# A change to a kernel

A Trainium2 kernel in Tile. Each change is traced through the code before it is run; then its result is given, and at the end why.

## The inputs

From the reference program:

~~~python
D_MODEL = 1024
BATCH = 1
SEQ = 256
DEPTH = 2
MEM_LEN = 256
HEAD_DIM = 64
N_SB_HEADS = 8
N_FOX_HEADS = 8
N_MEM_HEADS = 4
MEM_HEAD_DIM = 128
SB_W = N_SB_HEADS * HEAD_DIM
FOX_W = N_FOX_HEADS * HEAD_DIM
MEM_W = N_MEM_HEADS * MEM_HEAD_DIM
N_BRANCH = 3
IN_W = 3 * SB_W + 3 * FOX_W + N_FOX_HEADS + MEM_W
D_FF = ((8 * D_MODEL // 3 + 127) // 128) * 128
Q_BLOCK = 128
RMS_EPS = 1e-6
N_A_LAYERS = DEPTH // 2
N_B_LAYERS = DEPTH - N_A_LAYERS
CONV_WIDTH = 3
D_FF_2 = 2816
N_HEADS = 8
QK_NOPE_DIM = 128
QK_ROPE_DIM = 64
V_HEAD_DIM = 128
Q_LORA_RANK = 512
KV_LORA_RANK = 256
ROPE_THETA = 10000.0
_drawn_inputs = setup_inputs
def setup_inputs(seed=0):
    out = dict(first_inputs(seed))
    for name, value in second_inputs(seed + 1).items():
        if name != "x":
            out[name + "_2"] = value
    return out
def setup_inputs(seed=0):
    import zlib
    import numpy as np
    out = dict(_drawn_inputs(seed))
    spreads = {}
    factors = {'mem_norm_g': 4.584,
     'b_gate': 5.597,
     'a_mix_norm_2': 3.342,
     'b_mix_norm_2': 8.0,
     'b_q_norm_2': 8.0,
     'kv_in_norm_2': 8.0,
     'kv_norm_2': 8.0,
     'ffn_norm_2': 5.321,
     'final_norm_2': 2.793}
    for name, (base, spread) in spreads.items():
        noise = np.random.default_rng([zlib.crc32(name.encode()), seed]).standard_normal(out[name].shape)
        drawn = base * np.exp(spread * noise) if base else spread * noise
        out[name] = __import__('jax').numpy.asarray(drawn.astype(out[name].dtype))
    for name, factor in factors.items():
        out[name] = (out[name] * factor).astype(out[name].dtype)
    return out
~~~

## The kernel

This version passes the check below. Parts that the changes do not touch are left out, as marked.

~~~python
# ... lines 1 to 5 stand in the diff
from concourse import mybir
F32 = mybir.dt.float32
F32R = mybir.dt.float32r
AF = mybir.ActivationFunctionType
ALU = mybir.AluOpType
AX = mybir.AxisListType
PSUM = bass.MemoryType.PSUM
DRAM = bass.MemoryType.DRAM
P = 128
D = 1024
S = 256
NT = 2
KD = D // P
DFF = 2816
KF = DFF // P
DEPTH = 2
EPS = 1e-6
NEG = -1.0e30
def _by_k(w):
    return w.reshape(w.shape[0] // P, P, w.shape[1])
# ... lines 26 to 48 left out
def _gains(I):
    rows = []
    for l in range(DEPTH):
        rows += [I["ffn1_pre_g"][l], I["ffn1_post_g"][l], I["mix_pre_g"][l], I["mix_post_g"][l],
                 I["ffn2_pre_g"][l], I["ffn2_post_g"][l]]
    rows += [I["mem_norm_g"], I["a_mix_norm_2"][0], I["ffn_norm_2"][0], I["ffn_norm_2"][1], I["final_norm_2"]]
    rows.append(np.concatenate([I["b_q_norm_2"][0], I["kv_norm_2"], np.zeros(256, np.float32)]))
    return np.stack(rows)
# ... lines 57 to 59 left out
def _per_partition(I):
    cols = [I["a_conv_2"][0].reshape(3, 8, P).transpose(2, 1, 0).reshape(P, 24)]
    for l in range(DEPTH):
        cols.append(I["ffn_conv_2"][l].reshape(3, 44, P).transpose(2, 1, 0).reshape(P, 132))
    bf = np.zeros((P, DEPTH), np.float32)
    bf[:8] = I["b_forget"].T
    cols.append(bf)
    cols += [g.reshape(KD, P).T for g in (I["kv_in_norm_2"], I["b_mix_norm_2"][0])]
    return np.ascontiguousarray(np.concatenate(cols, axis=1))
PP_ACONV, PP_FCONV, PP_BF, PP_KV, PP_Q, PP_N = 0, 24, 288, 290, 298, 306
def _consts():
    i = np.arange(P)
    after = (i[:, None] > i[None, :])
# ... lines 73 to 80 left out
C_AFTER, C_ONES, C_STRICT, C_CMASK, C_COS, C_SIN, C_N = 0, 128, 256, 384, 512, 576, 640
class Act:
    def __init__(self, prog, nk):
        n = -(-nk // 4)
        self.hi = [prog.t4(F32R, "acth") for _ in range(n)]
        self.lo = [prog.t4(F32R, "actl") for _ in range(n)]
    def h(self, k, ts=slice(0, S)):
        return self.hi[k // 4][:, k % 4, ts]
    def l(self, k, ts=slice(0, S)):
        return self.lo[k // 4][:, k % 4, ts]
    def part(self, k, n, t):
        ts = slice(t * P, t * P + P)
        return [x[k // 4][:, k % 4:k % 4 + n, ts] for x in (self.hi, self.lo)]
    def blocks(self, k, n):
        return [x[k // 4][:, k % 4:k % 4 + n] for x in (self.hi, self.lo)]
class Task:
    def __init__(self, gen, due):
        self.gen, self.due, self.alive = gen, due, True
class Program:
    NW = 8
    NB4 = 18
    NB2 = 13
    NR = 5
# ... lines 104 to 116 stand in the diff
        self.nc, self.tc, self.stop = nc, tc, stop
        self.sources = {}
        pool = lambda name, **kw: ctx.enter_context(tc.tile_pool(name=name, bufs=1, **kw))
        self.cp, self.wp, self.ap_, self.sp = pool("const"), pool("w"), pool("act"), pool("work")
        self.pm, self.pz, self.pt = [pool(n, space=PSUM) for n in ("pmm", "pz", "ptr")]
        self.dp = pool("dram", space=DRAM)
        self.now, self.tasks, self.inside, self.scales = 0.0, [], False, []
    def spawn(self, gen, delay=0):
        t = Task(gen, self.now + delay)
        self.tasks.append(t)
        self.pump()
        return t
    def step(self, t):
        self.inside = True
        try:
            t.due = max(self.now, t.due) + next(t.gen)
        except StopIteration:
            t.alive = False
            self.tasks.remove(t)
# ... lines 136 to 151 left out
    def join(self, *tasks):
        self.until(lambda: not any(t is not None and t.alive for t in tasks))
    def following(self, task, gen):
        yield from self.wait(task)
        yield from gen
    def wait(self, *tasks):
        while any(t.alive for t in tasks):
            yield 400
# ... lines 160 to 163 left out
    def col(self, n, name):
        return self.sp.tile([P, n], F32, tag="col", bufs=16, name=name)
# ... lines 166 to 176 left out
    def take(self, src, i, parts=1):
        nc, w = self.nc, src.shape[2]
        raw = self.wp.tile([P, 1032], F32, tag="raw", bufs=self.NR, name="raw")
        hi = self.wp.tile([P, 1032], F32R, tag="hi", bufs=self.NW, name="hi")
        lo = self.wp.tile([P, 1032], F32R, tag="lo", bufs=self.NW, name="lo")
        for a in range(0, w, w // parts):
            cs = slice(a, a + w // parts)
            nc.sync.dma_start(out=raw[:, cs], in_=src[i][:, cs])
            self.last_hi = nc.scalar.copy(out=hi[:, cs], in_=raw[:, cs])
            nc.vector.tensor_tensor(out=lo[:, cs], in0=raw[:, cs], in1=hi[:, cs].bitcast(F32), op=ALU.subtract)
        return hi, lo
    def take_gained(self, src, i, gains, w):
        nc = self.nc
        raw = self.wp.tile([P, 1032], F32, tag="raw", bufs=self.NR, name="raw")
        hi = self.wp.tile([P, 1032], F32R, tag="hi", bufs=self.NW, name="hi")
        lo = self.wp.tile([P, 1032], F32R, tag="lo", bufs=self.NW, name="lo")
        n = w * len(gains)
        nc.sync.dma_start(out=raw[:, :n], in_=src[i][:, :n])
        for j, g in enumerate(gains):
            cs = slice(j * w, j * w + w)
            nc.scalar.mul(out=hi[:, cs], in_=raw[:, cs], mul=g)
            nc.vector.scalar_tensor_tensor(out=lo[:, cs], in0=raw[:, cs], scalar=g, in1=hi[:, cs].bitcast(F32),
                                           op0=ALU.mult, op1=ALU.subtract)
        return hi, lo
    def gain(self, name, half=False):
        g = self.sp.tile([P, D], F32, tag="gain", bufs=self.NG, name="gain")
        self.nc.sync.dma_start(out=g, in_=self.gains[GAIN[name]].partition_broadcast(P))
        if half:
            self.nc.gpsimd.tensor_scalar(out=g, in0=g, scalar1=0.5, scalar2=1.0, op0=ALU.mult, op1=ALU.mult)
        return g
    def mm_a(self, outs, x, k, t, hi, lo, first, last):
        nc = self.nc
        ts = slice(t * P, t * P + P)
        for ps, cs in outs:
            nc.tensor.matmul(ps, x.h(k, ts), hi[:, cs], start=first, stop=False)
            nc.tensor.matmul(ps, x.h(k, ts), lo[:, cs], start=False, stop=False)
        for ps, cs in outs:
            nc.tensor.matmul(ps, x.l(k, ts), hi[:, cs], start=False, stop=last)
        self.tick(sum(3 * ps.shape[1] / 2.4 for ps, _ in outs))
    def mm_b(self, ps, x, hi, lo, nk, base=0):
        nc = self.nc
        for k in range(nk):
            c = slice(base + k * P, base + k * P + P)
            nc.tensor.matmul(ps, hi[:, c], x.h(k), start=k == 0, stop=False)
            nc.tensor.matmul(ps, hi[:, c], x.l(k), start=False, stop=False)
            nc.tensor.matmul(ps, lo[:, c], x.h(k), start=False, stop=k == nk - 1)
            self.tick(3 * S / 2.4)
    def cols_b(self, src, blocks, x, nk, per, evac):
        ps = chunk = None
        for b in blocks:
            if b % per == 0:
                chunk = self.take(src, b // per)
            if b % 2 == 0:
                ps = self.mm_bank().rearrange("p (a q) -> p a q", q=S)
            self.mm_b(ps[:, b % 2], x, *chunk, nk, base=(b % per) * nk * P)
            if b % 2:
                evac(b - 1, ps)
    def rows_a(self, chunks, outs, x, done, head=0, tail=0, ready=(None, None)):
        nk = len(chunks)
        held = []
        ready = list(ready)
        def run(t, part):
            self.join(ready[t])
            for k, c in part:
                self.mm_a(outs[t], x, k, t, *c, first=k == 0, last=k == nk - 1)
        for k in range(nk):
            held.append((k, chunks[k]()))
            if k < head:
                run(0, held[-1:])
                if k == min(head, nk) - 1:
                    if head < nk:
                        run(1, held)
                        held = []
            elif k < nk - tail:
# ... lines 251 to 253 left out
        if head >= nk:
# ... lines 255 to 258 left out
        for t in range(NT):
            self.join(ready[t])
# ... lines 261 to 265 left out
    def whole(self, src, nk, per=1, parts=1, gains=None):
        kept = {}
        def one(k):
            if k % per == 0:
                g = gains and [self.pp[:, gains + j:gains + j + 1] for j in range(k, min(k + per, nk))]
# ... lines 271 to 274 left out
    def banks(self, n, w=512):
        ps = [[self.mm_bank(f"acc{t}{a}")[:, :w] for a in range(n)] for t in range(NT)]
        return ps, [[(p, slice(w * a, w * a + w)) for a, p in enumerate(ps[t])] for t in range(NT)]
    def split(self, dst, src, lo_engine=None):
        self.nc.scalar.copy(out=dst[0], in_=src)
        (lo_engine or self.nc.vector).tensor_tensor(out=dst[1], in0=src, in1=dst[0].bitcast(F32), op=ALU.subtract)
    def transposed(self, *parts):
        ps, w = self.tr_bank(), 0
        for n in parts:
            for c in range(n.shape[1] // P):
                self.nc.tensor.transpose(ps[:, w * P:w * P + P], n[:, c * P:c * P + P], self.ident)
                w += 1
        self.tick(w * 107)
        return ps[:, :w * P].rearrange("p (c q) -> p c q", q=P)
    def transpose_split(self, n, dst):
        self.split(dst, self.transposed(n))
    def rstd(self, sums):
        nc = self.nc
        v, r = self.col(1, "v"), self.col(1, "r")
# ... lines 294 to 299 left out
    def mean_sq(self, src, scale):
        junk = self.sp.tile([P, 512], mybir.dt.bfloat16, tag="junk", bufs=1, name="junk")
        ss = self.col(1, "ss")
# ... lines 303 to 308 left out
    def scaled(self, src, r, g):
        n = self.nrm(src.shape[1])
        self.nc.vector.scalar_tensor_tensor(out=n, in0=src, scalar=r, in1=g, op0=ALU.mult, op1=ALU.mult)
        return n
    def gained(self, ps, g):
        n = self.nrm().rearrange("p (c q) -> p c q", q=P)
        self.nc.vector.tensor_tensor(out=n, in0=ps, in1=g.unsqueeze(2).broadcast_to((P, 4, P)), op=ALU.mult)
        return n
    def pre_gain(self, t, g, x, r, delay):
        h = self.h[t]
        ns = []
        for a in range(2):
            cs = slice(a * 512, a * 512 + 512)
            ns.append(self.nrm())
            self.nc.vector.tensor_tensor(out=ns[a], in0=h[:, cs], in1=g[:, cs], op=ALU.mult)
        yield delay
        for a in range(2):
            self.transpose_split(ns[a], x.part(4 * a, 4, t))
        if r is not None:
            self.nc.gpsimd.tensor_copy(out=r[:, t:t + 1], in_=self.row_rstd(h))
    def pre_norm(self, t, g, x, delay, h=None):
        h = self.h[t] if h is None else h
        r = self.row_rstd(h)
        ns = [self.scaled(h[:, a * 512:a * 512 + 512], r, g[:, a * 512:a * 512 + 512]) for a in range(2)]
        yield delay
        for a in range(2):
            self.transpose_split(ns[a], x.part(4 * a, 4, t))
    def residual(self, t, ps, post):
        nc, h = self.nc, self.h[t]
        if post is not None:
            r = self.rstd([self.mean_sq(p, 1.0 / math.sqrt(D)) for p in ps])
        for a in range(2):
            cs = slice(a * 512, a * 512 + 512)
            if post is None:
                nc.vector.tensor_tensor(out=h[:, cs], in0=ps[a], in1=h[:, cs], op=ALU.add)
                continue
            y = self.sp.tile([P, 512], F32, tag="y", bufs=2, name="y")
            nc.vector.scalar_tensor_tensor(out=y, in0=ps[a], scalar=r, in1=post[:, cs], op0=ALU.mult, op1=ALU.mult)
            nc.vector.tensor_tensor(out=h[:, cs], in0=h[:, cs], in1=y, op=ALU.add)
    def row_scales(self):
        return self.sp.tile([P, NT], F32, tag="rows", bufs=2, name="rows")
    def across(self, r, ready):
        rb = self.sp.tile([P, S], F32, tag="rb", bufs=1, name="rb")
        def make():
            nc = self.nc
            yield from self.wait(*ready, *self.scales)
            self.scales = []
            ds = []
            for t in range(NT):
                d = self.sp.tile([P, P], F32, tag="diag", bufs=2, name="diag")
                nc.vector.tensor_scalar(out=d, in0=self.ident, scalar1=r[:, t:t + 1], scalar2=None, op0=ALU.mult)
                ds.append(d)
            yield self.DELAY["across"]
            ps = self.tr_bank()
            for t in range(NT):
                nc.tensor.matmul(ps[:, t * P:t * P + P], self.ones32, ds[t], start=True, stop=True)
            nc.vector.tensor_copy(out=rb, in_=ps[:, :S])
        return rb, self.spawn(make())
    def both(self, rb):
        return rb.unsqueeze(1).broadcast_to((P, 2, S))
    def out_proj(self, src, nk, x, post, nxt, tail=None, before={}, head=0, ready=(None, None)):
        ps, outs = self.banks(2)
        tasks = []
        tail = self.TAIL if tail is None else tail
        def then(t):
            self.residual(t, ps[t], post)
            yield from nxt(t)
        chunks = self.whole(src, nk)
        def chunk(k):
            self.join(*before.get(k, ()))
            return chunks[k]()
        self.rows_a([lambda k=k: chunk(k) for k in range(nk)], outs, x, lambda t: tasks.append(self.spawn(then(t))), tail=tail, head=head, ready=ready)
        return tasks
    def ffn(self, name, gw, uw, dw, l, x, r, ready, mid, nxt, early=None):
        nc = self.nc
        cols = lambda I, a, b: [I[gw][l][:, a:b], I[uw][l][:, a:b]]
        head = self.weights(f"{name}_gu0", KD, 1024, lambda I: _side_by_side(cols(I, 0, 512)))
        src = self.weights(f"{name}_gu", 2 * (KF - 4), 1024, lambda I: _woven(cols(I, 512, DFF)))
        dsrc = self.weights(f"{name}_dn", KF, D, lambda I: _by_k(I[dw][l]))
        hT = Act(self, KF)
        ps, outs = self.banks(2)
        def first(t):
# ... lines 391 to 393 left out
            nc.vector.scalar_tensor_tensor(out=a, in0=u, scalar=r[:, t:t + 1], in1=sg, op0=ALU.mult, op1=ALU.mult)
            yield self.DELAY["first"]
            self.transpose_split(a, hT.part(0, 4, t))
        rb, made = self.across(r, ready)
        self.rows_a(self.whole(head, KD, parts=2 if early else 1), outs, x, lambda t: self.spawn(first(t)), head=early or KD, ready=ready)
        rb = self.both(rb)
        self.join(made)
        for c in range(4, KF):
# ... lines 402 to 405 left out
            nc.vector.tensor_tensor(out=gu, in0=bank, in1=rb, op=ALU.mult)
            nc.scalar.activation(out=gu[:, 0], in_=gu[:, 0], func=AF.Silu)
            nc.vector.tensor_tensor(out=gu[:, 0], in0=gu[:, 0], in1=gu[:, 1], op=ALU.mult)
            self.split([d[:, 0] for d in hT.blocks(c, 1)], gu[:, 0])
        return self.out_proj(dsrc, KF, hT, mid(), nxt, head=self.OHEAD)
    def softmax(self, z, nh, nk, scale):
        nc = self.nc
        m, sums = self.col(nh, "m"), self.col(nh, "sums")
        p = self.t2(name="p", shape=(nh, nk))
        nc.vector.tensor_reduce(out=m, in_=z, axis=AX.X, op=ALU.max, negate=True)
        if scale != 1.0:
            nc.vector.tensor_scalar(out=m, in0=m, scalar1=scale, scalar2=None, op0=ALU.mult)
# ... lines 418 to 421 left out
    def weighted(self, kind, p, sums, nh, nk, v, d, dst):
        nc = self.nc
        r = self.col(nh, "rinv")
        nc.vector.reciprocal(out=r, in_=sums)
        nc.vector.tensor_tensor(out=p, in0=p, in1=r.unsqueeze(2).broadcast_to((P, nh, nk)), op=ALU.mult)
        yield self.DELAY[f"{kind}_norm"]
        pT = self.t2(name="pT", shape=(nh, nk // P, P))
        nc.scalar.copy(out=pT.rearrange("p h a q -> p (h a) q"), in_=self.transposed(p.rearrange("p h k -> p (h k)")))
        yield self.DELAY[f"{kind}_pT"]
        ps = self.tr_bank().rearrange("p (c q) -> p c q", q=P)
# ... lines 432 to 436 left out
        self.split(dst, ps[:, :nh // n])
    def keep_before(self, x, engine):
        x = x.rearrange("p (j q) -> p j q", q=P)
        engine.tensor_tensor(out=x, in0=x, in1=self.strict.unsqueeze(1).broadcast_to((P, 4, P)), op=ALU.mult)
    def pair_scores(self, zs, lhs, rhs, n):
        for i in range(n):
            for e in range(2):
                self.nc.tensor.matmul(zs[e][:, i], lhs(slice(64 * e, 64 * e + 64), i), rhs(slice(64 * e, 64 * e + 64), i),
                                      start=True, stop=True)
        self.tick(900)
    def stick_breaking(self, q, k, v, x):
        nc = self.nc
        lbs, hls = {}, {}
        def scores(a, b):
            zs = [self.z_bank() for _ in range(2)]
            self.pair_scores([z.rearrange("p (j q) -> p j q", q=P) for z in zs],
                             lambda rows, j: k[rows, j, a * P:a * P + P], lambda rows, j: q[rows, j, b * P:b * P + P], 4)
            for e, z in enumerate(zs):
# ... lines 455 to 459 left out
                nc.vector.scalar_tensor_tensor(out=lb, in0=z, scalar=0.0, in1=lb, op0=ALU.min, op1=ALU.subtract)
                nc.vector.tensor_tensor(out=z, in0=lb, in1=z, op=ALU.subtract)
                if a == b:
                    self.keep_before(z, nc.vector)
                self.split(hl, z)
# ... lines 465 to 477 left out
        for step, delay in ((lambda: scores(1, 1), "sb_z"), (lambda: scores(0, 1), "sb_ln"), (lambda: sums(1, 1), "sb_cum"),
                            (lambda: sums(0, 1), "sb_next"), (lambda: scores(0, 0), "sb_last"), (lambda: sums(0, 0), "sb_w")):
            step()
            yield self.DELAY[delay]
        for e in range(2):
# ... lines 483 to 491 left out
            self.split(x.blocks(2 * e, 2), ps)
    def decay(self, f, bias, got):
        nc = self.nc
        b8 = self.pp[:8, bias:bias + 1]
# ... lines 496 to 500 left out
        nc.vector.tensor_tensor_scan(out=c, data0=m, data1=sp, initial=0.0, op0=ALU.add, op1=ALU.subtract)
# ... lines 502 to 506 left out
        yield self.DELAY["decay"]
        cq = self.sp.tile([P, NT, 8], F32, tag="cq", bufs=1, name="cq")
        tr = self.tr_bank()
        for t in range(NT):
            nc.tensor.transpose(tr[:, t * 8:t * 8 + 8], c[:, t * P:t * P + P], self.ident[:8, :8])
# ... lines 512 to 514 left out
        for i in range(2):
            nc.gpsimd.tensor_tensor(out=c0[:, 4 * i:4 * i + 4], in0=ck[i][:, :, :P], in1=cm, op=ALU.subtract)
            nc.gpsimd.tensor_tensor(out=ck[i][:, :, P:], in0=ck[i][:, :, P:], in1=cm, op=ALU.subtract)
        got += [cq, ck, c0]
    def forgetting(self, q, k, v, decay, x, before):
        yield from self.wait(*before)
        tasks = []
        for t in range(NT):
            nh, n = 4 // (t + 1), (t + 1) * P
            for j0 in range(0, 4, nh):
                zs = [self.z_bank().rearrange("p (h k) -> p h k", k=n) for _ in range(2)]
                self.pair_scores(zs, lambda rows, i: q[rows, j0 + i, t * P:t * P + P], lambda rows, i: k[rows, j0 + i, :n], nh)
                tasks += [self.spawn(self.forgetting_unit(zs[e], t, e, j0, nh, v, decay, x)) for e in range(2)]
                yield self.DELAY["fox_gap"]
        yield from self.wait(*tasks)
    def forgetting_unit(self, z, t, e, j0, nh, v, decay, x):
# ... lines 531 to 534 left out
        for i in range(nh):
            h = h0 + i
            key = c0[:, h] if t == 0 else ck[h // 4][:, h % 4]
            nc.vector.scalar_tensor_tensor(out=z[:, i], in0=z[:, i], scalar=cq[:, t, h:h + 1], in1=key,
                                           op0=ALU.add, op1=ALU.subtract)
        p, sums = self.softmax(z, nh, n, 1.0)
        yield self.DELAY["fox_p"]
        yield from self.weighted("fox", p, sums, nh, n, lambda a, i: v[:, a, (h0 + i) * 64:(h0 + i) * 64 + 64], 64, x.part(h0 // 2, nh // 2, t))
    def memory_attention(self, q, k, v, x, before):
        yield from self.wait(*before)
        tasks = []
        for t in range(NT):
            for h0 in range(0, 4, 2):
                tasks.append(self.spawn(self.memory_unit(t, h0, q, k, v, x)))
                yield self.DELAY["mem_gap"]
        yield from self.wait(*tasks)
    def memory_unit(self, t, h0, q, k, v, x):
# ... lines 552 to 558 left out
        yield self.DELAY["mem_p"]
        yield from self.weighted("att", p, sums, 2, S, lambda a, i: v[:, a, (h0 + i) * P:(h0 + i) * P + P], P, x.part(h0, 2, t))
    def to_sbuf(self, dst, scale=None):
        def evac(b, ps):
            if scale is None:
                self.nc.vector.tensor_copy(out=dst[:, b:b + 2], in_=ps)
            else:
                self.nc.scalar.mul(out=dst[:, b:b + 2], in_=ps, mul=scale)
        return evac
    def memory_norm(self):
        x, g = Act(self, KD), self.gain("mem")
        def one(t):
            m = self.t4(name="memrow", shape=(D,))
            self.nc.sync.dma_start(out=m, in_=self.mem[t * P:t * P + P, :])
            yield from self.pre_norm(t, g, x, self.DELAY["mem_norm"], h=m)
        tasks = [self.spawn(one(0))]
        return x, tasks + [self.spawn(self.following(tasks[0], one(1)))]
    def memory_kv(self, l, x, ready):
# ... lines 577 to 581 left out
        self.join(*ready)
        self.cols_b(ksrc, range(4), x, KD, 1, self.to_sbuf(k))
        ps, outs = self.banks(1)
        self.rows_a(self.whole(vsrc, KD, 2), outs, x, lambda t: nc.scalar.copy(out=v[:, t], in_=ps[t][0]))
        return k, v
    def spill(self, a):
        d = self.dp.tile(list(a.shape), F32, tag="kv", bufs=2, name="kv")
# ... lines 589 to 594 left out
    def mixer(self, l, x, r, ready, mem, post, nxt):
        nc = self.nc
        part = lambda n: self.weights(f"in_{n}{l}", 4, 1024, lambda I: _by_col(_w_in(I, l)[n]))
# ... lines 598 to 609 left out
        ps = [[self.mm_bank("v"), self.mm_bank("v"), self.z_bank()] for _ in range(NT)]
        outs = [[(p[:, :344], slice(344 * a, 344 * a + 344)) for a, p in enumerate(ps[t])] for t in range(NT)]
        ft = []
        def done(t):
            rt = r[:, t:t + 1]
            nc.scalar.mul(out=vs[:, t, :344], in_=ps[t][0][:, :344], mul=rt)
            nc.scalar.mul(out=vs[:, t, 344:], in_=ps[t][1][:, :168], mul=rt)
            for dst, src in ((vf[:, t, :176], ps[t][1][:, 168:344]), (vf[:, t, 176:], ps[t][2][:, :336]), (fs[:, t], ps[t][2][:, 336:344])):
                nc.vector.tensor_scalar(out=dst, in0=src, scalar1=rt, scalar2=None, op0=ALU.mult)
            if t:
                ft.append(self.spawn(turn()))
        def turn():
            yield self.DELAY["f"]
            tr = self.tr_bank()
            for t in range(NT):
                nc.tensor.transpose(tr[:8, t * P:t * P + P], fs[:, t], self.ident)
# ... lines 626 to 628 left out
            yield from self.decay(f, PP_BF + l, decay)
        decay, self.mem_exps = [], 0
        rb, made = self.across(r, ready)
        self.rows_a(self.whole(src_v, KD), outs, x, done, ready=ready, head=KD)
        self.join(made)
        self.tc.keep_in_program_order(nc.scalar.preload_act_table_set("natural_log_exp_and_others"))
        def proj(n, scale=1.0):
            dst = self.t4(name=n)
            def evac(b, ps):
                nc.vector.scalar_tensor_tensor(out=dst[:, b:b + 2], in0=ps, scalar=scale, in1=self.both(rb), op0=ALU.mult, op1=ALU.mult)
            self.cols_b(part(n), range(4), x, KD, 1, evac)
# ... lines 640 to 642 left out
        tasks = [self.spawn(self.stick_breaking(qs, ks, vs, o[0]))]
        qf, kf = proj("qf", 0.125), proj("kf")
        tasks.append(self.spawn(self.forgetting(qf, kf, vf, decay, o[1], [ft[0], tasks[0]])))
        qm = proj("qm")
        tasks.append(self.spawn(self.memory_attention(qm, mk, mv, o[2], [tasks[1]])))
        halves = [slice(0, 512), slice(512, D)]
        gates = [[self.t4(name="gate", shape=(D,)) for _ in range(NT)] for _ in range(3)]
        for i in range(3):
# ... lines 651 to 653 left out
            def gate(t):
                for a, cs in enumerate(halves):
                    nc.vector.scalar_tensor_tensor(out=gates[i][t][:, cs], in0=ps[t][a], scalar=r[:, t:t + 1], in1=b[:, cs],
                                                   op0=ALU.mult, op1=ALU.add)
            self.rows_a(self.whole(src_g[i], KD), outs, x, gate, head=KD)
        self.until(lambda: self.mem_exps == 4)
        with self.tc.issue_after(self.last_exp.ins):
            for i in range(3):
                for t in range(NT):
                    nc.scalar.activation(out=gates[i][t], in_=gates[i][t], func=AF.Sigmoid)
        merged = Act(self, KD)
        made = []
        def merge(t):
            m = gates[0][t]
            yield self.DELAY["merge"]
            for a, cs in enumerate(halves):
                self.transpose_split(m[:, cs], merged.part(4 * a, 4, t))
        for i in range(3):
            self.join(tasks[i])
            ps, outs = self.banks(2)
            def branch(t):
                for a, cs in enumerate(halves):
                    y = gates[i][t][:, cs]
                    nc.vector.tensor_tensor(out=y, in0=ps[t][a], in1=y, op=ALU.mult)
                    if i:
                        (nc.gpsimd if i == 1 else nc.vector).tensor_tensor(out=gates[0][t][:, cs], in0=gates[0][t][:, cs], in1=y, op=ALU.add)
                if i == 2:
                    made.append(self.spawn(merge(t)))
# ... lines 682 to 688 stand in the diff
                                                op0=ALU.mult, op1=ALU.add)
    def conv3(self, *a):
        self.conv3_last(*a)
        self.conv3_rest(*a)
    def conv_mixer(self, x, r, ready, nxt):
        nc = self.nc
        cols = lambda I, a, b: [I["a_w_in_2"][0][:, D * i + a:D * i + b] for i in (1, 2, 0)]
        head = self.weights("a_in0", KD, 768, lambda I: _side_by_side(cols(I, 0, 256)))
        src = self.weights("a_in", 18, 1024, lambda I: _woven(cols(I, 256, D)))
        dsrc = self.weights("a_out", KD, D, lambda I: _by_k(I["a_w_out_2"][0]))
        y = Act(self, KD)
        ps = [[self.mm_bank("ca"), self.mm_bank("cb")[:, :S]] for _ in range(NT)]
        outs = [[(p[0], slice(0, 512)), (p[1], slice(512, 768))] for p in ps]
        rows = []
        def first(t):
            cc, p, b = [self.t2(name=n)[:, :S] for n in ("cc", "cp", "cb")]
            nc.scalar.mul(out=cc, in_=ps[t][0][:, :S], mul=r[:, t:t + 1])
            nc.vector.scalar_tensor_tensor(out=p, in0=ps[t][0][:, S:], scalar=r[:, t:t + 1], in1=cc, op0=ALU.mult, op1=ALU.mult)
            nc.scalar.mul(out=b, in_=ps[t][1], mul=r[:, t:t + 1])
            rows.append((p, b))
            if t:
                self.spawn(second(), self.DELAY["conv0"])
        def finish(c, p, b):
            z = self.t2(name="cz")[:, :S]
            self.conv3(z, p, PP_ACONV + 3 * c)
            nc.vector.tensor_tensor(out=z, in0=b, in1=z, op=ALU.mult)
            return z
        def second():
            for c in range(2):
                s = slice(c * P, c * P + P)
                ps = self.transposed(*[rows[t][i][:, s] for i in range(2) for t in range(NT)]).rearrange("p (i t) q -> p i (t q)", i=2)
                self.split([d[:, 0] for d in y.blocks(c, 1)], finish(c, ps[:, 0], ps[:, 1]), nc.gpsimd)
                yield self.DELAY["conv_gap"]
        rb, made = self.across(r, ready)
        self.rows_a(self.whole(head, KD), outs, x, first, head=self.HEAD, ready=ready)
        self.join(made)
        for c in range(2, KD):
            bank, bank2 = self.mm_bank("cv"), self.mm_bank("cv")
            parts = [bank[:, :S], bank[:, S:], bank2[:, :S]]
            for i in range(3):
                self.mm_b(parts[i], x, *self.take(src, 3 * (c - 2) + i), KD)
            cc, p = [self.t2(name=n)[:, :S] for n in ("cc", "cp")]
            nc.vector.tensor_tensor(out=cc, in0=parts[0], in1=rb, op=ALU.mult)
            nc.vector.tensor_tensor(out=p, in0=parts[1], in1=cc, op=ALU.mult)
            nc.gpsimd.tensor_tensor(out=p, in0=p, in1=rb, op=ALU.mult)
# ... lines 734 to 740 stand in the diff
        head = self.weights(f"cf_up0{l}", KD, 1024, lambda I: _side_by_side(cols(I, 0, 512)))
        src = self.weights(f"cf_up{l}", 36, 1024, lambda I: _woven(cols(I, 512, DFF)))
        dsrc = self.weights(f"cf_dn{l}", KF, D, lambda I: _by_k(I["ffn_w_down_2"][l]))
# ... lines 744 to 761 stand in the diff
            nc.vector.tensor_copy(out=gu[1], in_=ps[t][1])
            rows.append(gu)
            if t:
                self.spawn(second(), self.DELAY["conv0"])
        def second():
            for c in range(4):
                s = slice(c * P, c * P + P)
                finish(c, self.transposed(*[rows[t][i][:, s] for i in range(2) for t in range(NT)]).rearrange("p (i t) q -> p i (t q)", i=2))
                yield self.DELAY["cf_gap"]
        self.rows_a(self.whole(head, KD), outs, x, first, head=self.HEAD, ready=ready)
        for c in range(4, KF):
            bank = self.mm_bank("cf").rearrange("p (a q) -> p a q", q=S)
            for i in range(2):
                self.mm_b(bank[:, i], x, *self.take(src, 2 * (c - 4) + i), KD)
            finish(c, bank)
        return self.out_proj(dsrc, KF, hT, None, nxt, before=made, head=4)
    def rope(self, src, n, t):
        nc = self.nc
        out = self.t2(name="rope")[:, :n * 64].rearrange("p (n h c) -> p n h c", h=2, c=32)
        tmp = self.t2(name="ropet")[:, :n * 64].rearrange("p (n h c) -> p n h c", h=2, c=32)
        x = src
        cs, sn = [self.cst[:, c + 32 * t:c + 32 * t + 32].unsqueeze(1).broadcast_to((P, n, 32)) for c in (C_COS, C_SIN)]
        for a in range(2):
            nc.vector.tensor_tensor(out=out[:, :, a], in0=x[:, :, a], in1=cs, op=ALU.mult)
            nc.vector.tensor_tensor(out=tmp[:, :, a], in0=x[:, :, 1 - a], in1=sn, op=ALU.mult)
        nc.gpsimd.tensor_tensor(out=out[:, :, 0], in0=out[:, :, 0], in1=tmp[:, :, 0], op=ALU.subtract)
        nc.gpsimd.tensor_tensor(out=out[:, :, 1], in0=out[:, :, 1], in1=tmp[:, :, 1], op=ALU.add)
        return out.rearrange("p n h c -> p (n h c)")
    def latent(self, x, ready, nxt):
# ... lines 791 to 793 left out
        s_uk = self.weights("uk", 2, 1024, lambda I: _pairs(_pairs(_by_col(_head_cols(I["w_ukv_2"], 0, 128, 256, 8)))))
# ... lines 795 to 800 left out
        ckv, cq = Act(self, 2), Act(self, 4)
        kr = self.t2(name="kr")[:, :S]
        def kv(t, ps):
            n = self.scaled(ps[:, :256], norm(ps[:, :256], 256), g[:, 512:768])
            rk = ps[:, 256:320].rearrange("p (h c) -> p h c", h=2).unsqueeze(1).broadcast_to((P, 2, 2, 32))
            two = self.rope(rk, 2, t)
            yield self.DELAY["kv"]
            self.transpose_split(n, ckv.part(0, 2, t))
            nc.vector.tensor_copy(out=kr[:, t * P:t * P + P], in_=self.transposed(two)[:, 0])
        def qlat(t, ps):
            n = self.scaled(ps, norm(ps, 512), g[:, :512])
            yield self.DELAY["q"]
            self.transpose_split(n, cq.part(0, 4, t))
        def rows(x, chunks, t, w):
            ps = self.mm_bank("lat")[:, :w]
            for k, c in enumerate(chunks):
                self.mm_a([(ps, slice(0, w))], x, k, t, *(c() if callable(c) else c), first=k == 0, last=k == len(chunks) - 1)
            return ps
        kept = [[], []]
        def keep(i, c):
            kept[i].append(c())
            return kept[i][-1]
        tkv, tq = [], []
        for t in range(NT):
            self.join(ready[t])
            for i, (src, per, w, g0, then, tasks) in enumerate(((s_dkv, 3, 320, PP_KV, kv, tkv), (s_dq, 2, 512, PP_Q, qlat, tq))):
                chunks = kept[i] if t else [lambda i=i, c=c: keep(i, c) for c in self.whole(src, KD, per, gains=g0)]
                tasks.append(self.spawn(then(t, rows(x, chunks, t, w))))
        qr, tr = self.t4(name="qr"), []
        def qrope(t, ps):
            n = self.rope(ps.rearrange("p (n h c) -> p n h c", h=2, c=32), 8, t)
            yield self.DELAY["rope"]
            nc.scalar.copy(out=qr[:, :, t * P:t * P + P], in_=self.transposed(n))
        self.join(tq[0])
        uqr = [c() for c in self.whole(s_uqr, 4, 2)]
        tr.append(self.spawn(qrope(0, rows(cq, uqr, 0, 512))))
# ... lines 837 to 843 stand in the diff
        self.cols_b(s_uqn, range(4), cq, 4, 2, put(qn, nc.scalar.copy))
        self.join(*tr)
        v = [self.t4(name="mv", shape=(8, P)) for _ in range(NT)]
        x = Act(self, KD)
# ... lines 848 to 853 stand in the diff
        def done_v(t):
            for a in range(2):
                (nc.scalar.copy if a else nc.vector.tensor_copy)(out=v[t].rearrange("p h d -> p (h d)")[:, 512 * a:512 * a + 512], in_=ps3[t][a])
            self.v_done.append(t)
        self.rows_a(self.whole(s_uv, 2), outs3, ckv, done_v)
        return self.latent_out(s_o, x, units, nxt)
    def latent_out(self, src, x, units, nxt):
        ps, outs = self.banks(2)
        chunks, held, tasks, done = self.whole(src, KD), [], [], [0, 0]
        made = lambda e: len(units[e]) == 4 and not any(t.alive for t in units[e])
        def row(t, os=None, k=None):
            if k is None:
                k = done[t]
                done[t] += 1
            if k == len(held):
                held.append(chunks[k]())
            self.mm_a(os or outs[t], x, k, t, *held[k], first=k == 0, last=k == KD - 1)
        def then(t):
            self.residual(t, ps[t], None)
            yield from nxt(t)
        self.until(lambda: made(0))
        for k in range(4):
            row(0)
        while done[1] < 4 and not made(1):
            row(1)
        self.until(lambda: made(1))
        for t in range(NT):
# ... lines 881 to 885 left out
            tasks.append(self.spawn(then(t)))
        return tasks
    def latent_scores(self, units, second, qn, kn, qr, kr, v, x):
        nc = self.nc
        for e, t in ((0, 0), (0, 1), (1, 0), (1, 1)):
# ... lines 891 to 893 left out
            ts = slice(t * P, n)
            zs = [self.z_bank()[:, :2 * n].rearrange("p (h k) -> p h k", k=n) for _ in range(2)]
            for i in range(2):
                for u in range(2):
                    nc.tensor.matmul(zs[u][:, i], qn[e][:, 2 * i + u, ts], kn[e][:, 2 * i + u, :n], start=True, stop=False)
                for u in range(2):
                    rows = slice(64 * u, 64 * u + 64)
                    nc.tensor.matmul(zs[u][:, i], qr[rows, 2 * e + i, ts], kr[rows, :n], start=False, stop=True)
# ... lines 902 to 904 left out
            units[e] += [self.spawn(self.latent_unit(t, e, u, z, v, x)) for u, z in enumerate(zs)]
            yield self.DELAY["lat_gap"]
    def latent_unit(self, t, e, u, z, v, x):
        n = (t + 1) * P
        p, sums = self.softmax(z, 2, n, 192.0 ** -0.5)
        yield self.DELAY["lat_p"]
        while len(self.v_done) < NT:
            yield 400
        ts = slice(t * P, n)
        yield from self.weighted("lat", p, sums, 2, n, lambda a, i: v[a][:, 4 * e + 2 * i + u], P, [y[e][:, u:4:2, ts] for y in (x.hi, x.lo)])
    def run(self, out):
        nc = self.nc
        self.gains = self.dram("gains", (len(GAIN), D), _gains)
        ident = self.dram("ident", (P, P), lambda I: np.eye(P, dtype=np.float32))
        cst = self.dram("consts", (P, C_N), lambda I: _consts())
        ppd = self.dram("pp", (P, PP_N), _per_partition)
        xin = self.dram("x", (S, D), lambda I: I["x"].reshape(S, D))
        self.mem = self.dram("mem", (S, D), lambda I: I["mem"].reshape(S, D))
        self.h = [self.cp.tile([P, D], F32, tag=f"h{t}", name=f"h{t}") for t in range(NT)]
        self.ident = self.cp.tile([P, P], F32, name="ident")
        self.mhalf = self.cp.tile([P, 1], F32, name="mhalf")
        self.ones32 = self.cp.tile([P, P], F32, name="ones32")
        nc.vector.memset(self.mhalf, -0.5)
        nc.vector.memset(self.ones32, 1.0)
        g = self.cp.tile([P, KD], F32, name="g0")
        gd = self.dram("g0", (P, KD), lambda I: I["ffn1_pre_g"][0].reshape(KD, P).T)
        self.cst = self.cp.tile([P, C_N], F32, name="cst")
        self.pp = self.cp.tile([P, PP_N], F32, name="pp")
        self.strict = self.cst[:, C_STRICT:C_STRICT + P]
        self.cmask = self.cst[:, C_CMASK:C_CMASK + P]
        self.tri = self.cp.tile([P, 2 * P], F32R, name="tri")
        self.after, self.ones = self.tri[:, :P], self.tri[:, P:]
        def consts():
            nc.sync.dma_start(out=self.cst, in_=cst)
            nc.sync.dma_start(out=self.pp, in_=ppd)
            nc.scalar.copy(out=self.tri, in_=self.cst[:, C_AFTER:C_AFTER + 2 * P])
# ... lines 941 to 963 stand in the diff
                nc.gpsimd.tensor_copy(out=r[:, t:t + 1], in_=self.row_rstd(self.h[t]))
            yield 0
        def warm(n):
# ... lines 967 to 978 stand in the diff
            if state is None:
                return self.emit(out)
        x2, g2 = Act(self, KD), self.gain("ffnA")
        ready = self.conv_mixer(*state, lambda t: self.pre_norm(t, g2, x2, self.DELAY["n_conv"]))
        if self.stop == "conv":
            return self.emit(out, ready)
        x3 = Act(self, KD)
        def plain(t):
            r = self.row_rstd(self.h[t])
            ns = [self.nrm() for _ in range(2)]
            for a in range(2):
                nc.scalar.mul(out=ns[a], in_=self.h[t][:, a * 512:a * 512 + 512], mul=r)
            yield self.DELAY["n_ffnA"]
            for a in range(2):
                self.transpose_split(ns[a], x3.part(4 * a, 4, t))
        ready = self.conv_ffn(0, x2, ready, plain)
        if self.stop == "ffnA":
            return self.emit(out, ready)
        x4, g4 = Act(self, KD), self.gain("ffnB")
        ready = self.latent(x3, ready, lambda t: self.pre_norm(t, g4, x4, self.DELAY["n_mla"]))
# ... lines 999 to 1001 left out
        def final(t):
            if self.stop != "ffnB":
                r = self.row_rstd(self.h[t])
                for a in range(2):
                    cs = slice(a * 512, a * 512 + 512)
                    nc.sync.dma_start(out=out[t * P:t * P + P, cs], in_=self.scaled(self.h[t][:, cs], r, gf[:, cs]))
            yield 0
        self.join(*self.conv_ffn(1, x4, ready, final))
        if self.stop == "ffnB":
            self.emit(out)
    def layer(self, l, x, r, ready, consts):
        x2, r2 = Act(self, KD), self.row_scales()
        mem, g = [], []
        def mid():
# ... lines 1016 to 1019 left out
            g.append(self.gain(f"mix_pre{l}"))
            return self.gain(f"ffn1_post{l}", half=True)
        ready = self.ffn(f"ffn1_{l}", "ffn1_w_gate", "ffn1_w_up", "ffn1_w_down", l, x, r, ready, mid,
                         lambda t: self.pre_gain(t, g[0], x2, r2, self.DELAY[f"n_ffn1{l}"]), early=None if l else self.HEAD0)
        if self.stop == f"ffn1_{l}":
            return self.join(*ready, *(mem[1] if mem else []))
# ... lines 1026 to 1029 left out
        ready = self.mixer(l, x2, r2, ready, mem, post2, lambda t: self.pre_gain(t, pre2, x3, r3, self.DELAY["n_mix"]))
        if self.stop == f"mix_{l}":
            return self.join(*ready)
        x4, r4 = Act(self, KD), self.row_scales()
        def mid2():
            g.append(self.gain("ffn1_pre1" if l == 0 else "a_mix"))
            return self.gain(f"ffn2_post{l}", half=True)
        ready = self.ffn(f"ffn2_{l}", "ffn2_w_gate", "ffn2_w_up", "ffn2_w_down", l, x3, r3, ready, mid2,
                         lambda t: self.pre_gain(t, g[1], x4, r4, self.DELAY[f"n_ffn2{l}"]))
        if self.stop == f"ffn2_{l}":
            return self.join(*ready)
        return x4, r4, ready
    def emit(self, out, ready=()):
        self.join(*ready)
# ... lines 1044 to 1046 left out
def build(stop=None):
    import concourse.bacc as bacc
    nc = bacc.Bacc("TRN2", target_bir_lowering=False, num_devices=1, dynamic_dma_scratch_size=1024)
    out = nc.dram_tensor("out", (S, D), F32, kind="ExternalOutput").ap()
    with tile.TileContext(nc) as tc, ExitStack() as ctx:
# ... lines 1052 to 1055 left out
def kernel(**inputs):
    from concourse.bass_utils import run_bass_kernel_spmd
    nc, sources = build()
    I = {k: np.asarray(v) for k, v in inputs.items()}
# ... lines 1060 to 1062 left out
~~~

## The check

Each version is built for the chip and then run in the instruction-level simulator with its race detector on. The run must end, and the outputs must be finite and agree with the reference within bounds. A version can fail by a data race, a semaphore race, a deadlock, NaN or inf, wrong values, a read of memory that it has not written, or a refusal by the build. The simulator fills memory that was never written with NaN and refuses most reads of bytes that still belong to an earlier tile. Tile gives a tile its slot at its first write; tiles of one tag take their slots in the order in which the code first writes them, while other ready work may be reordered; a deadlock over slots is found when the kernel is built.

## Change 1, to the kernel above

~~~diff
--- before.py
+++ after.py
@@ -1,5 +1,5 @@
 import math
-from contextlib import ExitStack
+from contextlib import ExitStack, nullcontext
 import numpy as np
 import concourse.bass as bass
 import concourse.tile as tile
@@ -104,13 +104,13 @@
     NG = 3
     FINE = 2
     DELAY = dict(fox_norm=3300, att_norm=3300, lat_norm=3300, f=3000, merge=3000, scale=4500, across=9000, first=4000,
-                 fox_pT=3600, att_pT=3600, lat_pT=3600, sb_z=13000, sb_ln=6000, sb_cum=6000, sb_next=1000, sb_last=13000, sb_w=8000,
+                 fox_pT=3600, att_pT=3600, lat_pT=3600, sb_z=13500, sb_ln=7000, sb_cum=7000, sb_next=1000, sb_last=15000, sb_w=8000,
                  decay=8000, fox_gap=7000, fox_p=13900, mem_gap=3000, mem_p=19500, mem_norm=17000, conv0=2200, conv_gap=3000,
-                 cf_gap=4100, cf_gated=2000, cf_split=9500, kv=5500, q=4000, rope=5600, lat_gap=6000, lat_p=9000, n_conv=9000,
-                 n_ffnA=5500, n_mla=7500, n_ffn10=14900, n_ffn11=8100, n_mix=8300, n_ffn20=8300, n_ffn21=6500)
+                 cf_gap=4100, cf_gated=2000, cf_split=9500, kv=5500, q=4000, rope=5600, lat_gap=6000, lat_p=8000, n_conv=9000,
+                 start=1300, n_ffnA=5500, n_mla=7500, n_ffn10=14900, n_ffn11=8100, n_mix=8300, n_ffn20=8300, n_ffn21=6500)
     TAIL = 8
     HEAD = 8
-    HEAD0 = 1
+    HEAD0 = 3
     OHEAD = 2
     WARM = 2
     def __init__(self, nc, tc, ctx, stop=None):
@@ -682,7 +682,7 @@
             self.rows_a(self.whole(src_br[i], 4), outs, o[i], branch, head=4)
         return self.out_proj(src_out, KD, merged, post, nxt, head=KD, ready=made)
     def conv3_last(self, y, ps, col):
-        self.nc.scalar.mul(out=y, in_=ps, mul=self.pp[:, col + 2:col + 3])
+        self.last_tap = self.nc.scalar.mul(out=y, in_=ps, mul=self.pp[:, col + 2:col + 3])
     def conv3_rest(self, y, ps, col):
         for i in (1, 2):
             self.nc.vector.scalar_tensor_tensor(out=y[:, i:], in0=ps[:, :S - i], scalar=self.pp[:, col + 2 - i:col + 3 - i], in1=y[:, i:],
@@ -734,7 +734,7 @@
             z = finish(c, p, parts[2])
             nc.gpsimd.tensor_tensor(out=z, in0=z, in1=rb, op=ALU.mult)
             self.split([d[:, 0] for d in y.blocks(c, 1)], z, nc.gpsimd)
-        return self.out_proj(dsrc, KD, y, None, nxt)
+        return self.out_proj(dsrc, KD, y, None, nxt, tail=6, head=2)
     def conv_ffn(self, l, x, ready, nxt):
         nc = self.nc
         cols = lambda I, a, b: [I["ffn_w_up_2"][l][:, DFF * i + a:DFF * i + b] for i in range(2)]
@@ -744,18 +744,20 @@
         hT = Act(self, KF)
         ps, outs = self.banks(2)
         rows = []
-        made = {}
+        made, taps = {}, {}
         def finish(c, gu):
             y = self.t2(name="cy", shape=(2, S))
             for part in (self.conv3_last, self.conv3_rest):
                 for i in range(2):
                     part(y[:, i], gu[:, i], PP_FCONV + 132 * l + 3 * (c + KF * i))
+            taps[c] = self.last_tap
             nc.scalar.activation(out=y[:, 0], in_=y[:, 0], func=AF.Silu)
             made[c] = [self.spawn(gated(c, y), self.DELAY["cf_gated"])]
         def gated(c, y):
             nc.gpsimd.tensor_tensor(out=y[:, 0], in0=y[:, 0], in1=y[:, 1], op=ALU.mult)
             yield self.DELAY["cf_split"]
-            self.split([d[:, 0] for d in hT.blocks(c, 1)], y[:, 0], nc.gpsimd)
+            with self.tc.issue_after(taps[c + 1].ins) if c + 1 in taps else nullcontext():
+                self.split([d[:, 0] for d in hT.blocks(c, 1)], y[:, 0], nc.gpsimd)
         def first(t):
             gu = [self.t2(name=n) for n in ("cg", "cu")]
             nc.scalar.copy(out=gu[0], in_=ps[t][0])
@@ -837,7 +839,7 @@
         put = lambda dst, eng: (lambda b, ps: eng(out=dst[b // 4][:, b % 4:b % 4 + 2], in_=ps))
         self.join(*tkv)
         kn = [self.t4(name="kn") for _ in range(2)]
-        self.cols_b(s_uk, range(8), ckv, 2, 4, put(kn, nc.vector.tensor_copy))
+        self.cols_b(s_uk, range(4), ckv, 2, 4, put(kn, nc.vector.tensor_copy))
         self.join(*tq)
         tr.append(self.spawn(qrope(1, rows(cq, uqr, 1, 512))))
         qn = [self.t4(name="qn") for _ in range(2)]
@@ -848,6 +850,7 @@
         self.v_done = []
         units, second = [[], []], []
         scores = self.spawn(self.latent_scores(units, second, qn, kn, qr, kr, v, x))
+        self.cols_b(s_uk, range(4, 8), ckv, 2, 4, put(kn, nc.vector.tensor_copy))
         self.cols_b(s_uqn, range(4, 8), cq, 4, 2, put(qn, nc.scalar.copy))
         second.append(True)
         ps3, outs3 = self.banks(2)
@@ -941,23 +944,9 @@
         x, r = Act(self, KD), self.row_scales()
         def rows(t):
             for a in range(2):
-                cs = slice(a * 512, a * 512 + 512)
-                nc.sync.dma_start(out=self.h[t][:, cs], in_=xin[t * P:t * P + P, cs])
-                if t == a == 0:
-                    nc.sync.dma_start(out=self.ident, in_=ident)
-                    nc.sync.dma_start(out=g, in_=gd)
+                ps = self.transposed(self.h[t][:, a * 512:a * 512 + 512])
+                self.split(x.part(4 * a, 4, t), self.gained(ps, g[:, 4 * a:4 * a + 4]))
             yield 0
-            for a in range(2):
-                ps = self.transposed(self.h[t][:, a * 512:a * 512 + 512])
-                hi, lo = x.part(4 * a, 4, t)
-                if t or a:
-                    self.split((hi, lo), self.gained(ps, g[:, 4 * a:4 * a + 4]), nc.gpsimd)
-                    continue
-                for i in range(4):
-                    gc = g[:, i:i + 1]
-                    nc.scalar.mul(out=hi[:, i], in_=ps[:, i], mul=gc)
-                    nc.vector.scalar_tensor_tensor(out=lo[:, i], in0=ps[:, i], scalar=gc, in1=hi[:, i].bitcast(F32),
-                                                   op0=ALU.mult, op1=ALU.subtract)
             self.scales.append(self.spawn(scale(t), self.DELAY["scale"]))
         def scale(t):
             with self.tc.issue_after(self.last_hi.ins):
@@ -967,12 +956,16 @@
             ps = self.z_bank()
             for _ in range(n):
                 nc.tensor.matmul(ps[:, :P], self.ones32, self.ones32, start=True, stop=True)
+        nc.scalar.dma_start(out=self.ident, in_=ident)
+        nc.scalar.dma_start(out=g, in_=gd)
+        for t, a in ((0, 0), (0, 1), (1, 0), (1, 1)):
+            cs = slice(a * 512, a * 512 + 512)
+            (nc.scalar if t else nc.sync).dma_start(out=self.h[t][:, cs], in_=xin[t * P:t * P + P, cs])
         self.tc.keep_in_program_order(nc.scalar.preload_act_table_set("silu_and_others"))
         ready = [self.spawn(rows(0))]
         self.join(*ready)
         warm(self.WARM)
-        ready.append(self.spawn(rows(1)))
-        self.join(*ready)
+        ready.append(self.spawn(rows(1), self.DELAY["start"]))
         state = (x, r, ready)
         for l in range(DEPTH):
             state = self.layer(l, *state, consts if l == 0 else None)
~~~

### Trace

1. The hunks, in order.
   - Import: adds `nullcontext`.
   - `DELAY`: `sb_z`, `sb_ln`, `sb_cum`, `sb_last` and `lat_p` change, and `start=1300` is new. `HEAD0` goes from 1 to 3 (weight tags "raw", "hi", "lo").
   - `conv3_last`: keeps its ACT instruction as `self.last_tap`.
   - `conv_mixer`: `out_proj` gets `tail=6, head=2` (weight slots, two accumulator groups).
   - `conv_ffn`: `taps[c]`, with `issue_after` round the split.
   - `latent`: blocks 4 to 7 of `s_uk` move after the spawn of `latent_scores` (kn[1]).
   - `run`, `rows(t)`: loads are taken out, and every half goes through `gained` and `split`.
   - `run`, loads: `ident`, `g` and `h[1]` come from the ACT queue, `h[0]` from SP.
   - `run`, start: `rows(1)` is spawned with a delay of 1300, and the second `self.join(*ready)` is gone. This touches `ready`, `self.scales` and `r` (tag "rows").

2. Import and taps. `taps[c] = self.last_tap` is set after both `conv3_last` calls, so it names the ACT multiply of column c. In `gated(c, y)` the test `c + 1 in taps` runs when the split is traced, so the tap already exists and the edge points backwards in trace order. Could it deadlock over slots? Tap c+1 writes a new "cy" tile, while the split of c reads the "cy" tile of c. With `NB2 = 13` slots in that family, column c+1 does not need column c's slot. For c=21, `taps[22]` is absent and `nullcontext()` applies. The split's GpSimd subtract gets no `issue_after` edge, but it reads the `hi` that the ACT copy writes. No fault appears.

3. `conv_mixer` output with `head=2, tail=6`, nk=8. k=0: `run(0)`. k=1: `run(0)`, then `run(1, held)` with two chunks, and `held = []`. k=2: `k < nk - tail` is 2<2, false, so chunks 2 to 7 are held, six of `NW = 8`. The lines that drain them are left out. Are y blocks 0 and 1 traced by then? `second()` is spawned after `first(1)` with 2200 and 3000 between columns. The loop over c=2..7 ticks 3·8·320 = 7680 per column, about 46000 in all. Both blocks are long traced, and y block 7 is split just before the call.

4. `latent`. `cols_b(s_uk, range(4), ...)` takes chunk 0. The later call with `range(4, 8)` begins at b=4, `b % 4 == 0`, and takes chunk 1, and `put` writes `dst[1][:, 0:2]` and `[:, 2:4]`. All of kn[1] is therefore written, by the same names. Can `latent_scores` read kn[1] first? It does so for e=1. qn[1] already had its writer after the spawn, and `second.append(True)` still follows both calls. The lines that test `second` are left out (891 to 893), so this rests on them. ckv is still live, since `rows_a(..., ckv, done_v)` reads it later. kn[1] now takes its slot later than before and is held no longer.

5. The loads. `nc.scalar.dma_start` is HWDGE by the Trainium skill's DMA page, and there is no cast. All four halves of `h` are loaded before `rows` is spawned. `ident` is written before the transposes, and `g` before `gained`. `gained` reads PSUM and one broadcast SBUF operand and writes an `nrm` tile. `split` then reads SBUF on ACT and Vector. Every operand is legal.

6. `HEAD0 = 3` in the first `ffn`: k=0,1,2 run for t=0, and at k=2 `run(1, held)` uses three held chunks, within eight slots. `self.join(ready[t])` in `run` guards x for each t, so the missing join in `run()` does not expose x.

7. What else rested on `rows(1)` having ended before `self.layer`? `rows(t)` ends with `self.scales.append(self.spawn(scale(t), self.DELAY["scale"]))`. Before the change both appends had happened before `self.layer`. Now, at the call, only `scale(0)` is in `self.scales`, as `rows(1)` is due 1300 later. `layer` reaches `ffn`, which calls `self.across(r, ready)`. `make` begins with `yield from self.wait(*ready, *self.scales)`, whose arguments are evaluated once, at the first step of `make`. Is that step before `rows(1)` ends? `spawn` calls `self.pump()` with a due time of now. The printed calls from the spawn of `rows(1)` to there contain no matmul tick (`warm` has none). So the list is [rows(0), rows(1), scale(0)], and `scale(1)` is missing.

8. Timing, with now=0 at the start.
   - `rows(0)` ticks 2·4·107 = 856 and ends, so `scale(0)` is due at about 5356. `rows(1)` is due at 2156.
   - The first `mm_a` ticks 2·3·512/2.4 = 1280: now 2136. The second: 3416. `rows(1)` runs and ticks 856: now 4272. `scale(1)` is due at about 8772.
   - The third `mm_a`: 5552. `scale(0)` runs and writes `r[:, 0:1]`.
   - `make` polls every 400, so it is due by about 5952. The next tick brings now to 6832, and every task it awaits is dead.
   - `make` then emits, for t=0 and t=1, `nc.vector.tensor_scalar(out=d, in0=self.ident, scalar1=r[:, t:t + 1], ...)`.
   - `scale(1)` is not traced until 8772.

9. Could the hidden scheduler rescue this? The gap between the wake of `make` (about 5952) and `scale(1)` (about 8772) is 2800, more than two ticks of 1280, so the two do not fall in one pump. The wait before the use of `r` is not helped by `yield self.DELAY["across"]`, as both diag tiles are built before that yield. Dependencies follow traced order: the write of `r[:, 1:2]` is traced after the read and becomes a write-after-read, so the read is not held for it.

10. What the read returns. `r` is the first tile of tag "rows" and its column 1 has no writer yet. Its slot has no earlier tile, so its bytes are the NaN fill rather than another tile's data. The diag tile is `ident * r`, and a zero times NaN is NaN too, so the whole d[1] is NaN. The matmul with `ones32` puts NaN in `ps[:, 128:256]`, `rb` takes it, and `gu = bank * rb` for every column c from 4 carries it into hT. The residual stream and the output follow.

11. Correction to step 7: `self.scales = []` in `make` may drop `scale(1)` after it was appended. That loses no instruction, since the task stays in `self.tasks`. Its only effect is that nobody waits for it. `first(1)` also reads `r[:, 1:2]`, but only after all chunks of t=1 and so after 8772, so it is sound.

12. Ranking. Steps 2 to 6 close or rest on an unseen guard that already covered qn[1]. The fault in steps 7 to 10 is fixed by trace order and holds on every schedule. The builder sees a tile that already has a slot, through `scale(0)`, and legal operands. The forecast is a use of the unwritten column 1 of `r`, met as NaN on the way in the first ffn.

Verdict before the run: it produces NaN or inf (chance of passing: 6 in 100).

### Result

The version read memory that it had not written, or went out of bounds.

~~~text
RuntimeError: Attempt to read data for sbuf tensor rows_95 (id: 19) accessed memory that's uninitialized
~~~

## Trying a fix

Steps 7 to 10 already found this fault. The message's `rows_95` (id 19) is a tile of tag "rows", here `r`; its unwritten column 1 is read by the second diag write in `make`, because the one-time list from `*self.scales` lacks `scale(1)`.

~~~diff
--- before.py
+++ after.py
@@ -352,5 +352,6 @@
         def make():
             nc = self.nc
-            yield from self.wait(*ready, *self.scales)
+            yield from self.wait(*ready)
+            yield from self.wait(*self.scales)
             self.scales = []
             ds = []
~~~

`rows(1)` appends `scale(1)` before it ends, so a list read after the wait for `ready` holds both scale tasks, and both columns of `r` are written in the trace before the diag tiles. `make` then wakes near 10700 and takes its bank near 20900, with `self.join(made)` guarding `rb`. The slots held do not grow. The remaining risk is a later fault that this one hid, in the left-out lines of `latent_scores` or `rows_a`. Chance of passing: 86 in 100.

The patched version passed the check.

The run confirms that the patched version passes in the simulator; it was not run on a chip. The patch cures the fault: `self.scales` is now read after `rows(1)` has appended `scale(1)`. The delayed start stays, and the diag tiles are built only after both scale tasks have been traced. The doubts about `rows_a` and `latent_scores` were guesses at left-out lines. The other hunks passed together, and no run tested one alone. The printed lines show no second place to mend.

## Why change 1 failed

The deciding rule is that tracked dependencies follow traced order: a read traced before its writer is not held for it. It comes from the code and Tile's tracking; the refusal comes from the message. Before the change, `rows(1)` was spawned without a delay and had ended, with `scale(1)` appended, before `self.layer`. A chip would be harmed too, since leftover SBUF bytes would scale the t=1 half of `rb` (not run).

The trace in hindsight. The trace had the fault right, but not the predicted kind of failure: the run stopped at the read itself. Step 7 decided it, with step 8's clock, whose figures recount correctly (856, 2156, 4272, 8772).

Step 12 is false in "met as NaN on the way in the first ffn": the message reports an uninitialized read, so the NaN spread of step 10 was never reached. Step 12 also says too much in "Steps 2 to 6 close or rest on an unseen guard that already covered qn[1]": step 3 rests on the left-out drain in `rows_a`, which is not that guard.

Step 2 relied on slot handling in lines left out. Steps 3 and 4 relied on the unseen drain in `rows_a` and the unseen tests of `second`, and step 8 on the unseen pump. The failing result came in the run, after the build, so it settles the slot doubt of step 2; it does not settle the doubts of steps 3 and 4. The patched version keeps those lines and passes the simulator, and no second fault showed.

To carry over. When a change delays a spawned task or removes a join, look for waits that unpack a list this task appends to, and check that the list is complete at the moment of unpacking, or that something else has the late task's writes traced before their readers.
